# A change to a kernel

A Trainium2 kernel in Tile. Each change is traced through the code before it is run; then its result is given, and at the end why.

## The inputs

From the reference program:

~~~python
D_MODEL = 1024
BATCH = 1
SEQ = 1024
DEPTH = 1
DEC_BATCH = 1
DEC_SEQ = 256
PAST_LEN = 128
D_PLE = 256
D_CONV = D_MODEL // 2
D_RWKV = D_MODEL // 2
HEAD_SIZE = 64
N_HEADS = D_RWKV // HEAD_SIZE
LORA_W = 64
LORA_A = 64
LORA_G = 128
D_FF = 11 * D_MODEL // 4
NORM_EPS = 1e-6
GN_EPS = HEAD_SIZE * 1e-5
IN_SIZES = (D_CONV, D_CONV, D_CONV, D_RWKV, D_RWKV, D_RWKV,
            LORA_W + LORA_A, LORA_W + LORA_A, LORA_G, D_MODEL, D_MODEL)
IN_COLS = sum(IN_SIZES)
kernel_name = 'hybrid_bidir_conv_rwkv7_encoder'
_drawn_inputs = setup_inputs
def setup_inputs(seed: int = 0) -> dict:
    key = jax.random.key(seed)
    ks = iter(jax.random.split(key, 48))
    L = DEPTH
    def nrm(shape, scale):
        return scale * jax.random.normal(next(ks), shape, jnp.float32)
    def gain(shape):
        return 1.0 + nrm(shape, 0.05)
    return {
        'x_prompt': nrm((BATCH, SEQ, D_MODEL), 1.0),
        'x_sample': nrm((DEC_BATCH, DEC_SEQ, D_MODEL), 1.0),
        'p_prompt': nrm((DEPTH, BATCH, SEQ, D_PLE), 1.0),
        'p_sample': nrm((DEPTH, DEC_BATCH, DEC_SEQ, D_PLE), 1.0),
        'norm_mix_pre': gain((L, D_MODEL)),
        'norm_mix_post': gain((L, D_MODEL)),
        'norm_ffn_pre': gain((L, D_MODEL)),
        'norm_ffn_post': gain((L, D_MODEL)),
        'norm_ple_post': gain((L, D_MODEL)),
        'w_in': nrm((L, D_MODEL, IN_COLS), D_MODEL ** -0.5),
        'conv_w': nrm((L, 3, D_CONV), 3 ** -0.5),
        'conv_b': nrm((L, D_CONV), 0.02),
        'w_branch_a': nrm((L, D_CONV, D_MODEL), D_CONV ** -0.5),
        'shift_mu': jax.random.uniform(next(ks), (L, 2, LORA_W + LORA_A), jnp.float32, 0.2, 0.8),
        'decay_w0': -3.0 + nrm((L, 2, D_RWKV), 1.5),
        'decay_w2': nrm((L, 2, LORA_W, D_RWKV), 0.1),
        'iclr_a0': nrm((L, 2, D_RWKV), 0.5),
        'iclr_a2': nrm((L, 2, LORA_A, D_RWKV), LORA_A ** -0.5),
        'gate_g2': nrm((L, LORA_G, D_RWKV), LORA_G ** -0.5),
        'k_k': 0.85 + nrm((L, D_RWKV), 0.05),
        'k_a': 1.0 + nrm((L, D_RWKV), 0.05),
        'r_k': nrm((L, N_HEADS, HEAD_SIZE), 0.1),
        'gn_w': gain((L, D_RWKV)),
        'gn_b': nrm((L, D_RWKV), 0.02),
        'w_branch_b': nrm((L, D_RWKV, D_MODEL), D_RWKV ** -0.5),
        'w_out': nrm((L, D_MODEL, D_MODEL), D_MODEL ** -0.5),
        'w_up': nrm((L, D_MODEL, 2 * D_FF), D_MODEL ** -0.5),
        'ffn_conv_w': nrm((L, 3, 2 * D_FF), 3 ** -0.5),
        'ffn_conv_b': nrm((L, 2 * D_FF), 0.02),
        'w_down': nrm((L, D_FF, D_MODEL), D_FF ** -0.5),
        'w_ple': nrm((L, D_PLE, D_MODEL), D_PLE ** -0.5),
        'w_ple_gate': nrm((L, D_MODEL, D_MODEL), D_MODEL ** -0.5),
    }
def setup_inputs(seed=0):
    import zlib
    import numpy as np
    out = dict(_drawn_inputs(seed))
    spreads = {}
    factors = {'conv_b': 4.466,
     'decay_w2': 3.699,
     'k_k': 3.633,
     'k_a': 3.395,
     'gn_w': 3.322,
     'gn_b': 8.0,
     'ffn_conv_b': 3.845}
    for name, (base, spread) in spreads.items():
        noise = np.random.default_rng([zlib.crc32(name.encode()), seed]).standard_normal(out[name].shape)
        drawn = base * np.exp(spread * noise) if base else spread * noise
        out[name] = __import__('jax').numpy.asarray(drawn.astype(out[name].dtype))
    for name, factor in factors.items():
        out[name] = (out[name] * factor).astype(out[name].dtype)
    return out
~~~

## The kernel

This version passes the check below. Parts that the changes do not touch are left out, as marked.

~~~python
import numpy as np
import concourse.bass as bass
import concourse.tile as tile
from concourse import mybir
F32 = mybir.dt.float32
F32R = mybir.dt.float32r
AF = mybir.ActivationFunctionType
ALU = mybir.AluOpType
PSUM = bass.MemoryType.PSUM
DRAM = bass.MemoryType.DRAM
D = 1024
T = 1280
# ... lines 13 to 54 left out
    def sb(self, pool, shape, dt=F32, tag=None, bufs=None):
        kw = {} if bufs is None else dict(bufs=bufs)
        return pool.tile(shape, dt, name=tag, tag=tag, **kw)
# ... lines 58 to 101 left out
def build(tc, I, O, dbg=None, upto=99):
    b = B(tc, I, O)
    nc = tc.nc
    sb = b.sb
# ... lines 106 to 192 left out
    class Block:
# ... lines 194 to 197 left out
        def load(self, _):
            self.raw = sb(wp, [128, 8, 128], F32, "raw", 2)
            SP.dma_start(self.raw, w_in(self.off).rearrange("(k p) m -> p k m", p=128))
        def split(self, _):
            self.w = sb(wp, [128, 8, 128], F32R, "wh", 2), sb(wp, [128, 8, 128], F32R, "wl", 2)
            A.copy(self.w[0], self.raw)
            yield
            self.low.tensor_tensor(self.w[1], self.raw, self.w[0].bitcast(F32), ALU.subtract)
        def units(self):
# ... lines 207 to 209 left out
            for (t0, n), po in zip(TTS, PADS):
                ps = sb(pmm, [128, 512], F32, "mm")[:, 0:n]
                for k in range(8):
                    mm3(ps, (hi[:, k, :], lo[:, k, :]), ucm(t0, n)(k), k, 7)
                    yield n / 512 * 0.65
# ... lines 215 to 217 left out
    class Pair:
# ... lines 219 to 225 left out
        def units(self):
            for x in self.blocks:
                x.begin()
            for p, q in ((0, 0), (1, 0), (0, 1), (0, 2), (1, 1), (1, 2)):
                x, (t0, n), po = self.blocks[p], TTS[q], PADS[q]
                ps = sb(pmm, [128, 512], F32, "mm")[:, 0:n]
                for k in range(8):
                    mm3(ps, (x.w[0][:, k, :], x.w[1][:, k, :]), ucm(t0, n)(k), k, 7)
                    yield n / 512 * 0.65
# ... lines 235 to 237 left out
    class VBlock:
# ... lines 239 to 248 left out
        def split(self, p):
            if p in (0, 3):
                hi, lo = sb(wp, [128, 4, 256], F32R, "wh", 2), sb(wp, [128, 4, 256], F32R, "wl", 2)
            elif p == 1:
                hi, lo = sb(wk, [128, 4, 256], F32R, "vh"), sb(wk, [128, 4, 256], F32R, "vl")
# ... lines 254 to 256 left out
            yield
            V.tensor_tensor(lo, self.raw[p], hi.bitcast(F32), ALU.subtract)
            self.w.append((hi, lo))
        def units(self):
            n = 0
            for par, i2 in [(0, 0), (0, 1), (0, 2), (1, 0), (0, 3), (0, 4)] + [(1, i2) for i2 in range(1, 5)]:
                ps = sb(pmm, [128, 2, 256], F32, "mm")
                for j in range(2):
                    tk = slice((2 * i2 + j) * 128, (2 * i2 + j + 1) * 128)
                    for k in range(8):
# ... lines 267 to 271 left out
                        yield 0.33
# ... lines 273 to 275 left out
    class Fill:
# ... lines 277 to 288 left out
        def split_next(self):
            if self.ns < len(self.q):
                x, p = self.q[self.ns]
                yield from x.split(p)
                self.ns += 1
                self.load_next()
        def unit(self):
            if self.cur is None:
# ... lines 297 to 299 left out
                self.todo = [self.split_next() for _ in range(goal - max(self.planned, self.ns))]
                self.planned = goal
                self.n = 0
            t = next(self.cur, None)
# ... lines 304 to 314 left out
        def prepare(self):
            if next(self.todo[0], self) is self:
# ... lines 317 to 334 left out
    def z_block(d):
# ... lines 336 to 341 left out
        def done():
# ... lines 343 to 346 left out
            for (s0, n), (po, _) in zip(SEQS, SEQP):
# ... lines 348 to 548 left out
    class Branch:
# ... lines 550 to 552 left out
        def load(self, _):
            self.raw = sb(wp, [128, 4, 128], F32, "raw", 2)
            SP.dma_start(self.raw, I[("w_branch_a", "w_branch_b")[self.which]][0, :, self.j * 128:(self.j + 1) * 128].rearrange("(k p) m -> p k m", p=128))
        def split(self, _):
            self.w = sb(wp, [128, 4, 128], F32R, "wh", 2), sb(wp, [128, 4, 128], F32R, "wl", 2)
            A.copy(self.w[0], self.raw)
            yield
# ... lines 560 to 566 left out
        def units(self):
            (hi, lo), th, j = self.w, self.th, self.j
            for q, (t0, n) in enumerate(TTS):
                xh, xl = br[self.which][q]
                ps = sb(pmm, [128, 512], F32, "mm")[:, 0:n]
                for k in range(4):
                    mm3(ps, (hi[:, k, :], lo[:, k, :]), (xh[:, k, :], xl[:, k, :]), k, 3)
                    yield n / 512 * 0.65
# ... lines 575 to 589 left out
    class Out:
# ... lines 591 to 597 left out
        def split(self, p):
# ... lines 599 to 603 left out
            yield
            V.tensor_tensor(lo, self.raw[p], hi.bitcast(F32), ALU.subtract)
        def units(self):
            for i in self.tiles:
                for h in ((self.h,) if self.parts else (0, 1)):
                    yield from half_out(i, h)
                    t = turns[i][h] if i in turns else None
                    if t is not None:
                        yield from to_u2(t)
    HALF = 3
    turns = {4: (None, 0), 5: (1, None), 6: (2, 3), 8: (4, 5), 9: (6, 7)}
    def half_out(i, h):
# ... lines 616 to 619 left out
        for k in range(8):
            hi, lo = br["wo", h, k // 4]
            mm3(ps, (MG[q][:, k, 0, tk], MG[q][:, k, 1, tk]), (hi[:, k % 4, :], lo[:, k % 4, :]), k, 7)
            yield 0.65
# ... lines 624 to 664 left out
    def to_u2(i):
# ... lines 666 to 672 left out
        for j in range(2):
            ps = sb(pmm, [128, 4, 128], F32, "mm")
            for k in range(4):
                PE.transpose(ps[:, k, :], xss[i][:, (4 * j + k) * 128:(4 * j + k + 1) * 128], ident)
                yield 0.11
# ... lines 678 to 730 left out
    go = fill.run
# ... lines 732 to 778 left out
    for i in range(NT):
# ... lines 780 to 805 left out
        if i in (2, 3):
            for _ in fill.split_next():
# ... lines 808 to 823 left out
            V.tensor_tensor(S1["g2"][1], raw, S1["g2"][0].bitcast(F32), ALU.subtract)
        go((0, 0, 0, 2.6, 2.6, 2.6, 2.5, 2.6, 2.6, 2.6)[i])
    close(p0)
    p1b = pool("p1b", 1, side="right")
    cs1 = sb(p1b, [128, 1300], F32, "cs1")
    SP.dma_start(cs1, I["consts"][:, C_SCAN:C_BO])
    def mix(n, jobs):
        for us, j in jobs:
            go(us)
            j()
        fill.until(n + 1)
    fill.until(2)
    lora_load(0)
    lora_load(1)
    fill.pace = 0.6
    js = [(0.7, lambda i=i: g_out(i)) for i in range(NT)]
    for d in range(2):
        js.insert(3 + 4 * d, (0.7, lambda d=d: lora_split(d)))
    mix(2, [(3.0, run_side)] + js)
    sel = S1["sel"] = sb(p1, [128, DC], F32, "g2h")[:, 0:128]
    SP.dma_start(sel, I["consts"][:, C_BO:C_WI])
    fill.pace = 0.85
    rates = lambda d, hp: [(0.9, lambda: lora(d, hp, 0)), (2.0, lambda: lora(d, hp, 1))]
    for hp in range(4):
        if hp > 0:
            rk_prep(hp - 1)
            mix(2 + 2 * hp, rates(0, hp - 1) + [(5.5, lambda: bonus(hp - 1)), (2.5, lambda: bonus_t(hp - 1))])
        mix(3 + 2 * hp, (rates(1, hp - 1) if hp > 0 else [(2.4, run_side)])
            + [(1.2, lambda: kk_sum(hp)), (3.6, lambda: kk_norm(hp))])
    rk_prep(3)
    for us, j in rates(0, 3) + [(4.5, lambda: bonus(3)), (1.5, lambda: bonus_t(3)), (2.5, lambda: lora(1, 3, 0)), (2.6, lambda: lora(1, 3, 1))]:
        go(us)
        j()
    go(8.0)
    run_side()
    close(p1b, p1, psm, pt)
    pg = pool("pg", 4, PSUM, waits="tile")
    pa = pool("pa", 1, PSUM, waits="tile")
    wg = pool("wg", 1, side="right", waits="tile")
    wk = pool("wk", 1, side="right", waits="tile")
    for tg in ("vh", "vl"):
        sb(wk, [128, 4, 256], F32R, tg)
    sb(wk, [128, 8, 128], F32, "K", 1)
    LS = [sb(wk, [128, 3, 8, 64], F32, f"LS{i}") for i in range(4)]
    ZL = {}
    MT = [sb(wk, [128, 8, 64], F32, f"MT{i}") for i in range(2)]
    steps = [(0, g) for g in range(10)] + [(1, g) for g in (7, 6, 5, 4, 3, 2, 1, 0, 9, 8)]
    N = len(steps)
    st = {}
    vv = lambda t, g, par: t[par, g * 128:(g + 1) * 128, :].rearrange("(c t) m -> t c m", c=2)
    u4 = lambda t: t.rearrange("p (h c) t -> p h c t", c=2)
    halves = [slice(0, 64), slice(64, 128)]
    def load_k(n):
        if n < N:
            d, g = steps[n]
            st[n] = dict(K=sb(wk, [128, 8, 128], F32, "K", 1))
            (G if n == 0 else SP).dma_start(st[n]["K"].rearrange("p (h c) x -> p h (c x)", c=2), d_bk[d][:, g, :].rearrange("(h p) x -> p h x", p=128))
    def load_l(n):
        if n < N:
            d, g = steps[n]
            c, q = (d_cq[nm, d][:, g * 128:(g + 1) * 128].rearrange("(h p) x -> p h x", p=128) for nm in "cq")
            L = [LS[n % 4][:, i].rearrange("p (h c) t -> p h (c t)", c=2) for i in range(3)]
            e = G if n == 0 else SP
            for par in range(2):
                e.dma_start(L[par][halves[par]], c[halves[par]])
            e.dma_start(L[2], q)
    load_k(0)
    load_l(0)
    load_l(1)
    def load_v(n):
        if n >= N:
            return
        d, g = steps[n]
        SV = st[n]["SV"] = sb(wk, [128, 2, 2, 4, 64], F32, "SV", 2)
        if n in (0, 8, 10, 18):
            for par in range(2):
                V.memset(SV[halves[par], chunks(n)[0], par], 0.0)
        for par in range(2):
            SP.dma_start(SV[halves[1 - par], :, par].rearrange("t c h v -> t c (h v)"), vv(d_v, g, par))
    def a_gram(n, h):
# ... lines 904 to 911 stand in the diff
            SP.dma_start(S["W"], I["consts"][:, C_WI:C_N].rearrange("p (c j) -> p c j", c=8))
        K, L, Zl, AT = S["K"], LS[n % 4], ZL[n % 3], S["AT"]
        bc = lambda c: cst[:, c:c + 64].unsqueeze(1).broadcast_to((128, 4, 64))
        MS, MQ = bc(C_MS[d]), bc(C_MQ[d])
        pss = [sb(pg, [128, 4, 128], F32, "g") for par in range(2)]
        us = slice(4 * h, 4 * h + 4)
        for u in range(4):
            for par in range(2):
                rw = halves[par]
                PE.matmul(pss[par][:, u, :], K[rw, 4 * h + u, :], L[rw, par::2 - par, 4 * h + u, :], start=True, stop=True)
        cc, qc = slice(0, 64), slice(64, 128)
        for par in range(2):
            rw, ow, co, qo, ps = halves[par], halves[1 - par], par * 64, (1 - par) * 64, pss[par]
            V.tensor_tensor(AT[rw, us], ps[rw, :, cc], MS[rw], ALU.mult)
            V.tensor_tensor(L[ow, par, us], ps[ow, :, cc], MS[ow], ALU.mult)
            V.tensor_tensor(Zl[:, par, us, qo:qo + 64], ps[:, :, qc], MQ, ALU.mult)
            if h == 1:
                for hh in range(2):
# ... lines 930 to 935 stand in the diff
            for par in range(2):
                PE.transpose(pss[par][:, u, :], K[halves[par], u, :], ident[halves[par], halves[par]])
        for par in range(2):
            A.copy(Zl[:, par, :, par * 64:par * 64 + 64], pss[par])
    def load_u(n):
        Ut = st[n]["U"] = sb(wk, [128, 32, 32], F32, "U", 2)
        for r in range(4):
            SP.dma_start(Ut[r * 32:(r + 1) * 32], st[n]["dA"])
    def b_inv(n):
        d, g = steps[n]
        S = st[n]
        Ut = S["U"]
        W = S["W"]
        for i in (range(31) if d == 0 else range(31, 0, -1)):
            cs = slice(0, i // 4 + 1) if d == 0 else slice(i // 4, 8)
            js = slice(i + 1, 32) if d == 0 else slice(0, i)
            nc_, nj = cs.stop - cs.start, js.stop - js.start
            tm = sb(wk, [128, 8, 32], F32, "tm", 1)
            G.tensor_tensor(tm[:, cs, js], W[:, cs, i:i + 1].broadcast_to((128, nc_, nj)),
                            Ut[:, i:i + 1, js].broadcast_to((128, nc_, nj)), ALU.mult)
            G.tensor_tensor(W[:, cs, js], W[:, cs, js], tm[:, cs, js], ALU.add)
    def quads(d):
        b1, b2 = (0, 1) if d == 0 else (1, 0)
        c1, c2 = slice(b1 * 32, b1 * 32 + 32), slice(b2 * 32, b2 * 32 + 32)
        r1 = [slice(par * 64 + b1 * 32, par * 64 + b1 * 32 + 32) for par in range(2)]
        r2 = [slice(par * 64 + b2 * 32, par * 64 + b2 * 32 + 32) for par in range(2)]
        return c1, c2, r1, r2
    def b_out(n):
        W = st[n]["W"]
        dW = st[n]["dW"] = dr.tile([32, 32, 32], F32, name="dW", tag="dW", bufs=2)
        for r in range(4):
            SP.dma_start(dW.rearrange("u (c r) j -> r u c j", r=4)[r], W[r * 32:(r + 1) * 32])
    def b_back(n):
        d, g = steps[n]
        Mt, dW = MT[n % 2], st[n]["dW"]
        c1, c2, r1, r2 = quads(d)
        if n in (0, 1, 10, 11):
            for par in range(2):
                V.memset(Mt[r2[par], :, c1], 0.0)
        for par in range(2):
            for h in range(2):
                q = par * 2 + h
                SP.dma_start(Mt[q * 32:q * 32 + 32, :, h * 32:h * 32 + 32], dW[q * 8:q * 8 + 8].rearrange("u s j -> s u j"))
    def b_d(n):
        d, g = steps[n]
        c1, c2, r1, r2 = quads(d)
        Dm = st[n]["D"] = sb(wk, [128, 8, 32], F32, "Dm", 1)
        for par in range(2):
            V.transpose(Dm[r1[par]], MT[n % 2][r1[par], :, c1])
    def b_x2(n):
        d, g = steps[n]
        S = st[n]
        c1, c2, r1, r2 = quads(d)
        ps = sb(pg, [128, 4, 128], F32, "g")[:, 0:2, :].rearrange("p a (b j) -> p (a b) j", j=32)
        X2 = S["X2"] = sb(wk, [128, 8, 32], F32, "X2", 1)
        for u in range(8):
            for par in range(2):
                PE.matmul(ps[r2[par], u, :], S["AT"][r1[par], u, c2], S["D"][r1[par], u, :], start=True, stop=True)
        for par in range(2):
            A.copy(X2[r2[par]], ps[r2[par]])
    def b_m21(n):
        d, g = steps[n]
        S, Mt = st[n], MT[n % 2]
        c1, c2, r1, r2 = quads(d)
        ps = sb(pg, [128, 4, 128], F32, "g")[:, 0:2, :].rearrange("p a (b j) -> p (a b) j", j=32)
        for u in range(8):
            for par in range(2):
                PE.matmul(ps[r1[par], u, :], S["X2"][r2[par], u, :], Mt[r2[par], u, c2], start=True, stop=True)
        for par in range(2):
            A.copy(Mt[r1[par], :, c2], ps[r1[par]])
    def chunks(n):
        return (0, 1) if steps[n][0] == 0 else (1, 0)
    def c_p1(n, ci):
        S, c = st[n], chunks(n)[ci]
        SV, L = S["SV"], LS[n % 4]
        ps1 = sb(pa, [128, 4, 64], F32, "p1")
        for hp in range(4):
            for par in range(2):
                rw = halves[par]
                PE.matmul(ps1[rw, hp, :], L[:, par, 2 * hp + c, :], SV[:, c, par, hp, :], start=True, stop=True)
        R = S["R"] = sb(wk, [128, 4, 64], F32, "R", 1)
        A.copy(R, ps1)
    def c_keep(n, ci):
        S, c = st[n], chunks(n)[ci]
        Sc = S["Sc"] = sb(wk, [128, 4, 64], F32, "Sc", 1)
        for par in range(2):
            A.copy(Sc[halves[par]], S["SV"][halves[par], c, par])
    def c_sa(n, ci):
        S, c = st[n], chunks(n)[ci]
        SV, Mt, L = S["SV"], MT[n % 2], LS[n % 4]
        ps2 = sb(pa, [128, 4, 64], F32, "p1")
        psy = S["psy"] = sb(pa, [128, 4, 64], F32, "y")
        for hp in range(4):
            for par in range(2):
                rw, ow = halves[par], halves[1 - par]
                PE.matmul(psy[ow, hp, :], L[rw, 2, 2 * hp + c, :], SV[rw, c, par, hp, :], start=hp == 0, stop=False, skip_group_check=True)
            for par in range(2):
                rw = halves[par]
                PE.matmul(ps2[rw, hp, :], Mt[rw, 2 * hp + c, :], S["R"][rw, hp, :], start=True, stop=True)
        for par in range(2):
            A.copy(SV[halves[par], c, par], ps2[halves[par]])
    def c_z(n, ci):
        d, g = steps[n]
        S, order = st[n], chunks(n)
        c = order[ci]
        SV, Zl, Sc, psy = S["SV"], ZL[n % 3], S["Sc"], S["psy"]
        P = pend[:, d, :, 2 * g + c].unsqueeze(2)
        if not (ci == 1 and n in (7, 9, 17, 19)):
            ps3 = sb(pa, [128, 4, 64], F32, "p1")
            nSV, nc_ = (SV, order[1]) if ci == 0 else (st[n + 1]["SV"], chunks(n + 1)[0])
            for hp in range(4):
                for par in range(2):
                    rw, co = halves[par], par * 64
                    PE.matmul(ps3[rw, hp, :], Zl[:, par, 2 * hp + c, co:co + 64], SV[:, c, par, hp, :], start=True, stop=True)
            V.tensor_tensor(Sc, ps3, Sc, ALU.add)
            for par in range(2):
                rw = halves[par]
                V.tensor_tensor(nSV[rw, nc_, par], Sc[rw], P[rw].broadcast_to((64, 4, 64)), ALU.mult)
        for hp in range(4):
            for par in range(2):
                ow, qo = halves[1 - par], (1 - par) * 64
                PE.matmul(psy[ow, hp, :], Zl[:, par, 2 * hp + c, qo:qo + 64], SV[:, c, par, hp, :], start=False, stop=hp == 3, skip_group_check=True)
        if ci == 0:
            S["Y"] = sb(wk, [128, 2, 4, 64], F32, "Y", 1)
        A.copy(S["Y"][:, c], psy)
        if ci == 1:
            for par in range(2):
                SP.dma_start(vv(d_y[d], g, par), S["Y"][halves[1 - par]].rearrange("t c h v -> t c (h v)"))
    gnw, gnb = sb(wg, [128, DC], F32, "gnw"), sb(wg, [128, DC], F32, "gnb")
    for t, nm in ((gnw, "gn_w"), (gnb, "gn_b")):
        for par in range(2):
            SP.dma_start(t[:, par * 256:(par + 1) * 256].rearrange("p (h v) -> p h v", v=64),
                         I[nm][0].rearrange("(h p v) -> p h v", p=2, v=64)[par].unsqueeze(0).broadcast_to((128, 4, 64)))
    gts = []
    def gn_load(g, which):
        if not gts:
            for tg in ("cvp", "cvy"):
                t = sb(wq, [128, 2, DC], F32, tg)
                gts.extend((t[:, 0], t[:, 1]))
        tk = slice(g * 128, (g + 1) * 128)
        for i in which:
            SP.dma_start(gts[i].rearrange("t (q m) -> t q m", q=2), (d_y[0], d_y[1], d_v, d_g)[i][:, tk, :].rearrange("q t m -> t q m"))
        return gts
    def group_norm(g, t4):
        tk = slice(g * 128, (g + 1) * 128)
        y, y2, v, q = t4
        h8 = lambda t: t.rearrange("p (h v) -> p h v", v=64)
        bc = lambda t: t.unsqueeze(2).broadcast_to((128, 8, 64))
        V.tensor_tensor(y, y, y2, ALU.add)
        yield
        mean = sb(wg, [128, 8], F32, "gm", 2)
        V.tensor_reduce(mean, h8(y), mybir.AxisListType.X, ALU.add)
# ... lines 1088 to 1094 stand in the diff
        var = sb(wg, [128, 8], F32, "gv", 2)
        V.tensor_reduce(var, h8(y2), mybir.AxisListType.X, ALU.add)
        V.tensor_scalar(var, var, 1.0 / 64, 64e-5, ALU.mult, ALU.add)
        yield
        s = sb(wg, [128, 8], F32, "grs")
        A.activation(s, var, AF.Sqrt)
        yield
        rs = b.newton(wg, var, s, 8, "gr", V)
        yield
        V.tensor_tensor(h8(y), h8(y), bc(rs), ALU.mult)
        yield
        V.tensor_tensor(y, y, gnw, ALU.mult)
        yield
        V.tensor_tensor(y, y, gnb, ALU.add)
        yield
        V.tensor_tensor(h8(v), h8(v), bc(bon[:, g, :]), ALU.mult)
        yield
        V.tensor_tensor(y, y, v, ALU.add)
        yield
# ... lines 1114 to 1134 stand in the diff
    load_v(0)
    load_v(1)
    b_out(0)
    b_back(0)
    go(18.0)
    b_d(0)
    go(2.0)
    gn = iter(())
    def gap(us, g=0):
        k = max(1, round(us / 0.8))
        for _ in range(k):
            fill.run(us * share / k)
            if g:
                next(gn, None)
    for n in range(N):
        share = max(0.0, fill.left - TAIL) / (N - n) / 18.6
        nx, nx2 = n + 1 < N, n + 2 < N
        run_side()
# ... lines 1153 to 1181 stand in the diff
        gap(1.0, 1)
        c_sa(n, 1)
        if nx:
            b_back(n + 1)
        gap(1.5, 1)
        c_z(n, 1)
# ... lines 1188 to 1197 stand in the diff
            gl_g = steps[n][1]
            gl_t = gn_load(gl_g, (0, 1, 3))
    gn_load(gl_g, (2,))
    close(wk, pa, pg)
    pt = pool("pt3", 4, PSUM)
    ab = pool("ab", 1, side="right")
    pair = lambda nm, n: (sb(ab, [128, 4, n], F32R, nm + "h"), sb(ab, [128, 4, n], F32R, nm + "l"))
    br[0] = [pair(f"yc{q}", n) for q, (t0, n) in enumerate(TTS)]
    br[1] = [pair(f"ob{q}", n) for q, (t0, n) in enumerate(TTS)]
    def stage_yc(i):
        yc = sb(ab, [128, T], F32, "aj", 3)
        SP.dma_start(yc, d_yc[i * 128:(i + 1) * 128, :])
        fs = []
        for q, (t0, n) in enumerate(TTS):
            fs += [lambda q=q, t0=t0, n=n: A.copy(br[0][q][0][:, i, :], yc[:, t0:t0 + n]),
# ... lines 1213 to 1219 stand in the diff
    side(ycs[0] + [lambda: ycs.append(stage_yc(3))] + ycs[1] + [lambda: load_ob(0, 2)] + ycs[2] + [lambda: load_ob(2, 2)])
    side([lambda i=i: ycs[3][i]() for i in range(6)] + rest(group_norm(gl_g, gl_t)) + [lambda: load_ob(4, 4)])
    obs = {}
    def load_ob(i, n):
        while n > 0:
            if i < 4 or i == 6:
                o = sb(ab, [128, T], F32, "aj", 3) if i < 4 else sb(wq, [128, T], F32, "cvp")
                w, ts = 2, (o[:, 0:512], o[:, 512:1024])
            else:
                w, ts = 1, (sb(wq, [128, DC], F32, "gth", 2) if i > 7 else sb(wg, [128, DC], F32, ("gnw", "gnb")[i % 2]),)
            for j, t in enumerate(ts):
                SP.dma_start(t, d_ob[(i + j) * 128:(i + j + 1) * 128, :])
                obs[i + j] = t
            i, n = i + w, n - w
    def stage_ob(i):
        q = min(i // 4, 2)
        tk = slice(i * 128 - TTS[q][0], (i + 1) * 128 - TTS[q][0])
        ps = sb(pt, [128, 4, 128], F32, "tp")
        for k in range(4):
            PE.transpose(ps[:, k, :], obs[i][:, k * 128:(k + 1) * 128], ident)
        hi, lo = (t[:, :, tk] for t in br[1][q])
        A.copy(hi, ps)
        V.tensor_tensor(lo, ps, hi.bitcast(F32), ALU.subtract)
    fill.until(first_branch)
    run_side()
    fill.pace = 0.6
    close(up)
    gp = pool("gp", 1, side="left")
    fcol = sb(gp, [128, 176], F32, "fcol")
    MGb = sb(gp, [128, 8, 2, 256], F32R, "MGb")
    ga, gb = pool("ga", 1, side="left"), pool("gb", 1, side="left")
    MG += [sb(ga, [128, 8, 2, 512], F32R, "MG0"), sb(gb, [128, 8, 2, 512], F32R, "MG1"), MGb]
    br["i", 0, 0].gate()
    load_ob(8, 2)
    br["i", 1, 0].gate()
    go(4.0)
    for i in range(NT):
        stage_ob(i)
        if i == 1:
            br["i", 0, 1].gate()
        if i == 3:
            br["i", 0, 2].gate()
        if i == 7:
            br["i", 1, 1].gate()
        go(0.9)
    fill.until(first_out - 4)
    gpost, gffn = sb(ab, [128, D], F32, "yc2h"), sb(ab, [128, D], F32, "yc2l")
    fill.until(first_out - 1)
    SP.dma_start(gpost, I["norm_mix_post"].broadcast_to((128, D)))
    SP.dma_start(gffn, I["norm_ffn_pre"].broadcast_to((128, D)))
    fill.until(first_out)
    close(pt)
    pm4 = pool("pm4", 6, PSUM)
    for i in range(2):
        load_res(i)
    fill.until(len(items) - 4)
    NK = FF // 128
    NG = NK // 2
    visits = [(kb, (j,)) for j in range(2) for kb in range(N0)] + [(kb, (0, 1)) for kb in range(N0, NK - 2)]
    visits += [(kb, (j,)) for j in range(2) for kb in (NK - 2, NK - 1)]
    ks_ = [kb for kb, js in visits if 1 in js]
    NV, NP = len(visits), 2 * N0
    TILES = (slice(0, 4), slice(4, 10))
    raws, S3, combs, blocks, unread = {}, {}, {}, {}, {}
    def raw_pool(v):
        return (gr, "raw2") if v > 1 and v % 2 == 0 else (wp, "raw")
    def load_up(v):
        if v < NV:
            raws[v] = []
            for vb in range(2):
                c = (visits[v][0] + vb * NK) * 128
                src = I["w_up"][0, :, c:c + 128].rearrange("(k p) m -> p k m", p=128)
                if v == 2 and vb == 0:
                    raws[v].append(S2)
                    continue
                pl, tg = raw_pool(v)
                r = sb(pl, [128, 8, 128], F32, tg, 2)
                SP.dma_start(r, src)
                raws[v].append(r)
    def left(g, between=lambda: None):
# ... lines 1300 to 1352 left out
    def plain(v, run):
# ... lines 1354 to 1357 left out
        for i in range(2):
# ... lines 1359 to 1368 left out
            for h in range(2):
                ps = sb(pm5, [128, 512], F32, *(("X", 4), ("Y", 2))[h])[:, 0:n]
                for kh in range(2):
# ... lines 1372 to 1377 left out
                    yield i, h, kh
# ... lines 1379 to 1382 left out
    def visit(v, between):
# ... lines 1384 to 1386 left out
        for q in range(7):
# ... lines 1388 to 1412 left out
            yield q
# ... lines 1414 to 1472 left out
    S2 = [sb(u5, [128, 4, 128], F32, "S3", 2) for _ in range(2)]
# ... lines 1474 to 1482 left out
    first = lambda: run_side(next(late))
    for v in range(N0):
        for at in plain(v, one if v else first):
            if (v, at) in ((0, (0, 1, 1)), (1, (0, 0, 1))):
                for _ in to_u2(8 + v):
# ... lines 1488 to 1526 left out
    for v in range(NP, NV):
        for q in visit(v, (lambda: run_side(next(spread))) if v == NV - 4 else two):
# ... lines 1529 to 1741 left out
def kernel(**inputs):
# ... lines 1743 to 1758 left out
    return tuple(r.results[0][f"out_{name}"] for name, _ in _OUTS)
~~~

## The check

Each version is built for the chip and then run in the instruction-level simulator with its race detector on. The run must end, and the outputs must be finite and agree with the reference within bounds. A version can fail by a data race, a semaphore race, a deadlock, NaN or inf, wrong values, a read of memory that it has not written, or a refusal by the build. The simulator fills memory that was never written with NaN and refuses most reads of bytes that still belong to an earlier tile. Tile gives a tile its slot at its first write; tiles of one tag take their slots in the order in which the code first writes them, while other ready work may be reordered; a deadlock over slots is found when the kernel is built.

## Change 1, to the kernel above

~~~diff
--- before.py
+++ after.py
@@ -904,8 +904,6 @@
         d, g = steps[n]
         S = st[n]
         if h == 0:
-            if n < 3:
-                ZL[n] = sb(wk, [128, 2, 8, 128], F32, f"ZL{n}")
             S["AT"] = sb(wk, [128, 8, 64], F32, "AT", 3)
             S["dA"] = dr.tile([32, 32, 32], F32, name="dA", tag="dA", bufs=2)
             S["W"] = sb(wk, [128, 8, 32], F32, "W", 2)
@@ -930,6 +928,8 @@
                     q = par * 2 + hh
                     SP.dma_start(S["dA"][q * 8:q * 8 + 8].rearrange("u s t -> s u t"), AT[q * 32:q * 32 + 32, :, hh * 32:hh * 32 + 32])
     def a_t(n):
+        if n < 3:
+            ZL[n] = sb(wk, [128, 2, 8, 128], F32, f"ZL{n}")
         K, Zl = st[n]["K"], ZL[n % 3]
         pss = [sb(pg, [128, 8, 64], F32, "g") for par in range(2)]
         for u in range(8):
@@ -1088,7 +1088,8 @@
         V.tensor_scalar(mean, mean, 1.0 / 64, None, ALU.mult)
         yield
         V.tensor_tensor(h8(y), h8(y), bc(mean), ALU.subtract)
-        yield
+        for _ in range(3):
+            yield
         A.activation(y2, y, AF.Square)
         yield
         yield
@@ -1114,21 +1115,21 @@
         pq = lambda t: t.rearrange("t (p h v) -> t p h v", p=2, v=64)
         V.tensor_tensor(v.rearrange("t (h p v) -> t p h v", p=2, v=64), pq(y), pq(q), ALU.mult)
         SP.dma_start(d_ob[tk, :], v)
-    go(9.0)
+    go(12.6)
+    a_t(0)
     for h in range(2):
         a_gram(0, h)
         go(1.2)
     load_u(0)
     b_inv(0)
-    a_t(0)
     load_k(1)
     load_l(2)
-    go(14.0)
+    go(10.4)
+    a_t(1)
     for h in range(2):
         a_gram(1, h)
         go(1.2)
     load_u(1)
-    a_t(1)
     load_k(2)
     b_inv(1)
     go(8.0)
@@ -1153,29 +1154,32 @@
         load_l(n + 3)
         b_x2(n)
         c_p1(n, 0)
-        gap(1.3)
         if n >= 11:
             gn = group_norm(gl_g, gl_t)
+        if nx2:
+            a_t(n + 2)
+        else:
+            gap(0.8)
         b_m21(n)
         c_keep(n, 0)
         if nx2:
             a_gram(n + 2, 0)
-        gap(0.6)
+        else:
+            gap(1.0)
         c_sa(n, 0)
         if nx2:
             a_gram(n + 2, 1)
-        gap(1.0)
+        else:
+            gap(1.0)
         c_z(n, 0)
         if nx2:
             load_u(n + 2)
             b_inv(n + 2)
         if n >= 11:
             gn_load(gl_g, (2,))
-        gap(2.4, 1)
+        gap(3.2, 1)
         c_p1(n, 1)
         c_keep(n, 1)
-        if nx2:
-            a_t(n + 2)
         load_k(n + 3)
         if nx:
             b_out(n + 1)
@@ -1188,10 +1192,10 @@
         fill.until(v_block + 1)
         if nx2:
             load_v(n + 2)
-        gap(4.9, 1)
+        gap(5.5, 1)
         if nx:
             b_d(n + 1)
-        gap(5.9, 1)
+        gap(7.4, 1)
         for _ in gn:
             pass
         if n >= 10:
@@ -1213,7 +1217,7 @@
                    lambda q=q, t0=t0, n=n: V.tensor_tensor(br[0][q][1][:, i, :], yc[:, t0:t0 + n], br[0][q][0][:, i, :].bitcast(F32), ALU.subtract)]
         return fs
     def rest(gen):
-        return [lambda: next(gen, None) for _ in range(14)]
+        return [lambda: next(gen, None) for _ in range(16)]
     ycs = [stage_yc(i) for i in range(3)]
     go(4.0)
     fill.pace = 0.3
~~~

### Trace

1. The diff in order.
- `a_gram`: drops the creation of `ZL[n]` for n < 3 (pool `wk`, tags `ZL0` to `ZL2`).
- `a_t`: gains that creation.
- `group_norm`: one `yield` becomes three after the mean subtraction.
- Prologue: `go(9.0)` becomes 12.6, `a_t(0)` and `a_t(1)` precede their `a_gram` calls, and `go(14.0)` becomes 10.4.
- Loop: `a_t(n + 2)` moves from after `c_keep(n, 1)` to between `c_p1(n, 0)` and `b_m21(n)`. This touches PSUM tag `g`, `K` and `ZL`. Gap lengths change, three of them only when `nx2` is false.
- `rest`: 14 calls become 16.

2. Is `ZL[n]` always created before use? `a_gram` binds `ZL[n % 3]` at its top.
- n=0: `a_t(0)` stands directly above the `a_gram(0, h)` loop.
- n=1: `a_t(1)` stands above `a_gram(1, h)`.
- n=2: loop trip 0 calls `a_t(2)`, then `b_m21(0)`, `c_keep(0, 0)`, `a_gram(2, 0)`.
- n=3: index 0 exists already.

No KeyError arises.

3. Are all bytes of Zl written before `c_z` reads them? `a_t` writes `Zl[:, par, :, par * 64:par * 64 + 64]`, that is columns 0:64 for par 0 and 64:128 for par 1. `a_gram` writes `Zl[:, par, us, qo:qo + 64]` with qo = (1-par)*64, the other half, in two u halves. The regions are disjoint and together cover the tile, so exchanging the two writers changes no value. For n=0, 1 and 2 the tile's first write is now the ScalarE copy in `a_t`, and `c_z` comes after both.

4. Could the earlier write into ZL overtake a reader? On trip n, `a_t(n + 2)` writes `ZL[(n+2) % 3]`, the tile of n-1. For n=5 that is index 1, last read by `c_z(4, 1)`, which is emitted in trip 4. Trip 5's `c_z(5, ·)` reads index 2 and trip 6's reads index 0. The write-after-read is on one tile and the reader is earlier in program order, so a tracked dependency covers it.

5. K, one slot. `a_t(1)` needs `st[1]["K"]`. `load_k(1)` stands after `b_inv(0)`, before `go(10.4)`, so it is there. `load_k(2)` follows `a_gram(1, ·)`. On trip n, K(n+2) is read by `a_t(n+2)` and both `a_gram(n+2, h)`, and only then comes `load_k(n + 3)`. For n=0 that is K(2) read, then K(3) loaded. At n=17, `a_t(19)` reads the K loaded by `load_k(19)` in trip 16. At n=18, `nx2` is false. `load_k` rebinds `st[n]` to a new dict, and nothing has stored into `st[n + 3]` earlier, since `load_v` reaches only n+2. No key is lost.

6. PSUM slots of tag `g`: four. Trip order is now `b_x2` (1), `a_t` (2), `b_m21` (1), `a_gram(·,0)` (2), `a_gram(·,1)` (2). `b_x2`'s tile is freed by its `A.copy(X2…)`, and `a_t`'s pair by its two `A.copy` lines. The first four claims fit at once. `a_gram(n+2, 0)` then reuses slots whose releasing copies are already emitted. Each release depends only on earlier instructions: `c_z(n-1, 1)` for the Zl copy, and `c_sa(n-1, 1)` for R. No cycle over slots can form.

7. Do the moved transposes collide in a bank? `pss` tiles are [128,8,64] fp32 = 2048 bytes, one bank each. par 0 and par 1 read different row halves, `K[halves[par], u, :]`, and the Trainium skill's PSUM page says different row tiles may not access one bank × quadrant at the same time. Here they go to `pss[0]` and `pss[1]`, separate tiles and so separate banks. The open `psy` group lives in pool `pa`, tag `y`, and is opened only in `c_sa`, after `a_t`. No clearing of its bits results.

8. Pool layout. In `wk`, `ZL0` still precedes `AT`, and `ZL1` is still next after the trip-0 tags. `ZL2` now comes before `Sc`. Tags, shapes and counts are the same, so the byte total is unchanged.

9. Does work the scan needs from the filler still come early enough? Before `load_v(0)` the go calls total 9+2.4+14+2.4+8 = 35.8 before and 12.6+2.4+10.4+2.4+8 = 35.8 after. Whether a fractional remainder is carried is in `Fill`, left out. In the loop, gaps before `load_v(n+2)` shrink from 7.8 to 5.7, but `fill.until(v_block + 1)` stands directly before it and takes up the difference.

10. Gap totals. Old: 1.3+0.6+1.0+2.4+1.0+1.5+4.9+5.9 = 18.6. New with `nx2`: 3.2+1.0+1.5+5.5+7.4 = 18.6. For n=18 and 19 it is 18.6+0.8+1.0+1.0 = 21.4, while `share` still divides by 18.6. With X filler left above TAIL at n=18, trip 18 uses 0.575X and trip 19 uses 0.425X·1.15 = 0.489X, an overrun of 0.064X. Could that reach a `Branch` unit before `br[0]` is filled? If X is about two trips of work at share below 1, X is under 37.2 and the overrun under about 2.4. TAIL's value and the item sizes are left out. TAIL must already cover `go(4.0)`, so a crossing is not shown.

11. `group_norm` yields. Before: add, mean, subtract, square (2), var, sqrt, newton, rs, gnw, gnb, v multiply, v add = 13, so 14 `next` calls finish it. After: 15 yields, 16 calls. `rest` gives 16, so the last part with the `d_ob` store runs before `load_ob(4, 4)` overwrites `gnw` and `gnb`.

12. In-loop group norm. Creation runs no body. `gn_load(gl_g, (2,))` precedes the first gap with g=1, so v's load is emitted before `h8(v)` is read. Steps per trip are 4+1+2+7+9 = 23, above 16, and `for _ in gn: pass` drains any rest before the next load. y2 is read by the add, overwritten by Square, then reduced, in program order; the extra yields only spread these out.

13. Weighing. Every moved read has its writer earlier, every slot chain runs backwards, and the yield count matches. The riskiest new access is `a_t(n + 2)` writing the ZL tile of n-1, closed by `c_z(n-1, 1)` having been emitted in the previous trip. What remains open is the small overrun into TAIL in the last two trips. The forecast is that the version passes.

Verdict before the run: it passes the check (chance of passing: 86 in 100).

### Result

The version passed the check. It also gave the right result on a Trainium2 chip.

## Why change 1 passed

A near version produced NaN or inf:

~~~text
NonfiniteError: d_ob_67 has 65536 nan elements, 100%
~~~

From that version to this one:

~~~diff
--- before.py
+++ after.py
@@ -1218,5 +1218,5 @@
         return fs
     def rest(gen):
-        return [lambda: next(gen, None) for _ in range(14)]
+        return [lambda: next(gen, None) for _ in range(16)]
     ycs = [stage_yc(i) for i in range(3)]
     go(4.0)
~~~

The version could most easily have broken in `rest(group_norm(gl_g, gl_t))`, the only drain of the last group that has a fixed number of calls. `for _ in range(3)` raises the yields of `group_norm` from 13 to 15, so 16 `next` calls are needed to reach the end, and `range(16)` supplies them.

With `range(14)` the generator stops after `V.tensor_tensor(h8(v), h8(v), bc(bon[:, g, :]), ALU.mult)`. The addition of v, the product with `q` and `SP.dma_start(d_ob[tk, :], v)` are never emitted. `steps[19]` is (1, 8), so `gl_g` is 8 and rows 1024 to 1151 of `d_ob` are never written. `load_ob(8, 2)` reads those rows as one 128 by 512 transfer, exactly the 65536 elements of the message, all NaN because the simulator fills unwritten memory with NaN. That this transfer is the one reported is likely; the message names only `d_ob_67`.

Inside the loop the count does not matter, because `for _ in gn: pass` drains whatever is left. The deciding rule comes from the code: a generator with 15 yields ends on call 16. The old `range(14)` was right for 13 yields.

The trace in hindsight. The forecast was right. Step 11 decided it: 13 yields and 14 calls before, 15 and 16 after, which recount correctly.

Step 6 is false in "Each release depends only on earlier instructions: `c_z(n-1, 1)` for the Zl copy, and `c_sa(n-1, 1)` for R". `R` is copied from a `p1` tile of pool `pa`, so it releases no slot of tag `g`. The `g` claims of `b_x2` and `b_m21` are released by the copies to `X2` and `Mt`.

Step 10 left open an overrun of 0.064X into TAIL, resting on left-out lines and a guess at X. The pass settles that it does no harm on this run. Step 9 noted that `Fill` is largely unprinted; the pass settles that doubt too.

To carry over. When yields are added to a generator that one caller drains with a fixed number of `next` calls, count the yields and check that the calls number one more, so that the final store is emitted. Check each caller separately, since one that drains to exhaustion hides the miscount.
